# A change to a kernel

A Trainium2 kernel in raw Bass. Each change is traced through the code before it is run; then its result is given, and at the end why.

## The inputs

From the reference program:

~~~python
D_MODEL = 1024
BATCH = 1
SEQ = 256
DEPTH = 1
DEC_BATCH = 8
DEC_SEQ = 4
PAST_LEN = 2048
PAGE_SIZE = 128
HEAD_DIM = 64
NSA_HEADS = 8
NSA_KV_HEADS = 2
NSA_GROUP = NSA_HEADS // NSA_KV_HEADS
CMP_BLOCK = 32
CMP_STRIDE = 16
CMP_HIDDEN = 2 * HEAD_DIM
SEL_BLOCK = 64
N_SEL = 16
WINDOW = 512
FOX_HEADS = 8
D_FF = 3 * D_MODEL
CONV_W = 3
Q_BLOCK = 128
SEL_Q_BLOCK = 32
D_QA = NSA_HEADS * HEAD_DIM
D_KVA = NSA_KV_HEADS * HEAD_DIM
D_FOX = FOX_HEADS * HEAD_DIM
IN_SIZES = (D_QA, D_KVA, D_KVA, D_KVA, D_KVA, D_KVA, D_KVA, 3 * NSA_HEADS, D_FOX, D_FOX, D_FOX, FOX_HEADS, D_MODEL, D_MODEL)
D_IN = sum(IN_SIZES)
ATTN_SCALE = HEAD_DIM ** -0.5
FORGET_BIAS = 3.0
FORCED_SCORE = 1e6
NEG_INF = -1e30
TINY = 1e-30
EPS = 1e-6
kernel_name = 'nsa_fox_parallel_convffn_step'
~~~

The reference program's inputs, by name, type and shape:

~~~text
x_prompt: float32 [1, 256, 1024]
x_sample: float32 [8, 4, 1024]
cache_cmp_k: float32 [1, 160, 128, 2, 64]
cache_cmp_v: float32 [1, 160, 128, 2, 64]
cache_sel_k: float32 [1, 160, 128, 2, 64]
cache_sel_v: float32 [1, 160, 128, 2, 64]
cache_fox_k: float32 [1, 160, 128, 8, 64]
cache_fox_v: float32 [1, 160, 128, 8, 64]
cache_fox_logf: float32 [1, 160, 128, 8]
state_win_k: float32 [1, 8, 512, 2, 64]
state_win_v: float32 [1, 8, 512, 2, 64]
state_ffn_conv: float32 [1, 8, 2, 3072]
page_table: int32 [8, 16]
norm_attn_g: float32 [1, 1024]
w_in: float32 [1, 1024, 4896]
b_forget: float32 [1, 8]
q_norm_a_g: float32 [1, 64]
k_norm_cmp_g: float32 [1, 64]
k_norm_sel_g: float32 [1, 64]
k_norm_win_g: float32 [1, 64]
cmp_pe_k: float32 [1, 32, 64]
cmp_w1_k: float32 [1, 32, 64, 128]
cmp_b1_k: float32 [1, 128]
cmp_w2_k: float32 [1, 128, 64]
cmp_pe_v: float32 [1, 32, 64]
cmp_w1_v: float32 [1, 32, 64, 128]
cmp_b1_v: float32 [1, 128]
cmp_w2_v: float32 [1, 128, 64]
q_norm_b_g: float32 [1, 64]
k_norm_b_g: float32 [1, 64]
w_o_a: float32 [1, 512, 1024]
w_o_b: float32 [1, 512, 1024]
w_out: float32 [1, 1024, 1024]
norm_ffn_g: float32 [1, 1024]
w_up: float32 [1, 1024, 3072]
w_gate: float32 [1, 1024, 3072]
conv_w: float32 [1, 3, 3072]
conv_b: float32 [1, 3072]
w_down: float32 [1, 3072, 1024]
~~~

## The kernel

This version passes the check below. Parts that the changes do not touch are left out, as marked.

~~~python
from contextlib import ExitStack, contextmanager
import numpy as np
import concourse.bass as bass
from concourse import mybir
F32 = mybir.dt.float32
F32R = mybir.dt.float32r
I32 = mybir.dt.int32
U32 = mybir.dt.uint32
ALU = mybir.AluOpType
ACT = mybir.ActivationFunctionType
AX = mybir.AxisListType
P = 128
D = 1024
KD = D // P
SEQ = 256
QT = SEQ // P
DB, DS = 8, 4
NS = DB * DS
NTOK = SEQ + NS
PAST = 2048
PAGE = 128
HD = 64
NH = 8
NG = 2
NR = NH // NG
KVW = NG * HD
FW = NH * HD
CS = 16
NCH = PAST // CS
PCH = SEQ // CS
CH = 2 * HD
NSELB = PAST // 64
NSEL = 16
WIN = 512
FF = 3 * D
SLOTS = 16
EPS = 1e-6
NEG = -1e30
FAR = 1e35
TINY = 1e-30
MIN_NORMAL = 1.17549435e-38
SCALE = HD ** -0.5
NPOOL = (DB * (PAST // PAGE) * 5) // 4
(O_QA, O_CK, O_CV, O_SK, O_SV, O_WK, O_WV, O_NG, O_FQ, O_FK, O_FV, O_FF, O_GA, O_GB, D_IN) = np.cumsum(
    [0, FW, KVW, KVW, KVW, KVW, KVW, KVW, 3 * NH, FW, FW, FW, NH, D, D]).tolist()
ZW = O_GA
ZC = 356
NZC = ZW // ZC
ZQ = ZC // 4
CONST_GROUPS = {
    "base": ("ident", "headones", "upto", "eighth", "fold", "foldhalf", "rowhead", "tokenrow"),
    "prompt": ("pmask",),
    "alibi": ("pbias",),
    "cmp": ("pcbias", "pcmask", "chunkhead"),
    "nsa": ("wdist", "ndist", "cdist", "nslope"),
    "select": ("sdist", "sshift", "groupsum", "nsagroup", "before"),
    "fox": ("later", "nmask", "foxhead", "foxcum", "newupto", "foxbatch", "foxrowhead"),
}
def shape_constants():
    f = np.float32
    p = np.arange(P)
    parts = {}
    parts["ident"] = np.eye(P, dtype=f)
    parts["headones"] = (p[:, None] // HD == p[None, :] // HD).astype(f)
    s = np.arange(SEQ)
    parts["upto"] = (p[:, None] <= s[None, :]).astype(f)
    parts["later"] = (p[:, None] > p[None, :]).astype(f)
    dist = (np.arange(QT)[None, :, None] * P + p[:, None, None]) - s[None, None, :]
    head_slopes = np.exp2(-8.0 * np.arange(1, NH + 1) / NH)
    parts["pbias"] = np.where(dist[:, 1:] >= 0, -head_slopes[None, :, None] * dist[:, 1:], NEG).astype(f).reshape(P, -1)
    parts["pmask"] = np.where(dist[:, 1] >= 0, 0, NEG).astype(f)
    b4, h, t = p // 32, (p // DS) % NH, p % DS
    slot = np.arange(SLOTS)
    parts["sdist"] = (PAST + t[:, None, None] - (SLOTS * np.arange(32)[None, None, :] + slot[None, :, None])).astype(f).reshape(P, -1)
    w = WIN + t[:, None, None] - (4 * p[None, None, :] + np.arange(4)[None, :, None])
    parts["wdist"] = np.where(w <= WIN, w, FAR).astype(f).reshape(P, -1)
    key = np.arange(P)
    kb, kt = key // DS, key % DS
    new = np.zeros((P, 2, P), f)
    newm = np.zeros((P, 2, P), f)
    for half in range(2):
        ok = (kb[None, :] == half * 4 + b4[:, None]) & (kt[None, :] <= t[:, None]) & (key[None, :] < NS)
        new[:, half] = np.where(ok, t[:, None] - kt[None, :], FAR)
        newm[:, half] = np.where(ok, 0, NEG)
    parts["ndist"] = new.reshape(P, -1)
    by_pair = 32 * b4 + DS * h + t
    row_of = np.empty(P, int)
    row_of[32 * (h // 2) + 8 * b4 + DS * (h % 2) + t] = by_pair
    parts["nmask"] = newm[row_of].reshape(P, -1)
    parts["foxbatch"] = (row_of[:, None] == p[None, :]).astype(f)
    cdist = PAST + t[:, None] - (CS * key[None, :] + 2 * CS - 1)
    parts["cdist"] = np.where(key[None, :] < NCH - 1, cdist, FAR).astype(f)
    c = np.arange(PCH)
    pc = (np.arange(QT)[None, :, None] * P + p[:, None, None]) - (CS * c + 2 * CS - 1)[None, None, :]
    okc = (pc >= 0) & (c < PCH - 1)
    slopes = np.exp2(-8.0 * np.arange(1, NH + 1) / NH)
    parts["pcbias"] = np.where(okc[:, :, None, :], -slopes[None, None, :, None] * pc[:, :, None, :], NEG).astype(f).reshape(P, -1)
    parts["pcmask"] = np.broadcast_to(okc[:, :, None, :], (P, QT, NH, PCH)).astype(f).reshape(P, -1)
    parts["chunkhead"] = (p[:, None] // PCH == np.arange(FW)[None, :] // HD).astype(f)
    parts["sshift"] = (np.exp2(-8.0 * (h + 1) / NH)[:, None] * (32 * SLOTS * (p // 32))[None, :]).astype(f)
    parts["nslope"] = (-np.exp2(-8.0 * (h + 1) / NH)).astype(f)[:, None]
    parts["groupsum"] = ((b4[:, None] == b4[None, :]) & (h[:, None] // NR == h[None, :] // NR)
                         & (t[:, None] == t[None, :])).astype(f)
    parts["foxhead"] = (h[:, None] == np.arange(FW)[None, :] // HD).astype(f)
    parts["nsagroup"] = (h[:, None] // NR == np.arange(KVW)[None, :] // HD).astype(f)
    parts["rowhead"] = (h[:, None] == np.arange(NH)[None, :]).astype(f)
    nb = NSELB - 2
    parts["before"] = np.broadcast_to((np.arange(nb)[None, :] < np.arange(nb)[:, None]).astype(f).reshape(1, -1), (P, nb * nb))
    tok = np.zeros((P, 2, P), f)
    cum = np.zeros((P, 2, P), f)
    for half in range(2):
        same = (key[:, None] < NS) & (kb[:, None] == half * 4 + b4[None, :])
        tok[:, half] = same & (kt[:, None] == t[None, :])
        cum[:, half] = same & (kt[:, None] <= t[None, :])
# ... lines 115 to 221 left out
def stage_project(c, z, z_at, w, w_first, w_loaded, wh, wl, chunks):
# ... lines 223 to 230 left out
    with c.stage() as ctx:
# ... lines 232 to 313 left out
        def _(pe):
# ... lines 315 to 326 left out
            def turn_tails():
                pe.wait_ge(z_out[0], NZC - 1)
                pe.wait_ge(z_out[1], NZC - 1)
                for n, off in enumerate((O_CK, O_CV)):
                    for t in range(QT):
                        ins = nc.tensor.transpose(U[1][:, (n * QT + t) * P:(n * QT + t + 1) * P], z[:, t, off:off + KVW], c.k("ident"))
# ... lines 333 to 423 left out
        def _(act):
# ... lines 425 to 445 left out
            def root(group):
                act.wait_ge(sumsq, rank[group] + 1)
                lo, n = rs_at[group], sum(heads for _, heads in groups[group])
                nc.scalar.activation(rs[:, :, lo:lo + n], rs[:, :, lo:lo + n], ACT.Sqrt, scale=1.0 / HD, bias=c.eps[:, :]).then_inc(roots, 1)
            def queries(group, t):
# ... lines 451 to 455 left out
                for g in range(2):
# ... lines 457 to 459 left out
                    if t < 2:
                        dst = (c.qp if q == 0 else c.fqp)[rows, :, t * P:(t + 1) * P]
                        ins = nc.scalar.activation(dst, src, ACT.Copy, scale=gain)
                    elif q == 0:
                        ins = nc.scalar.activation(c.qb[rows, :, :].rearrange("p b (h t) -> p h b t", t=DS)[:, g * NR:(g + 1) * NR],
                                                   src[:, :, 0:NS].rearrange("p r (b t) -> p r b t", t=DS), ACT.Copy, scale=gain)
                    else:
                        for j in range(4):
                            for half in range(2):
                                lo = (j * 2 + half) * P
                                dst = c.fqb[rows, lo:lo + 160].rearrange("p (b x) -> p b x", x=40)[:, :, DS * g:DS * (g + 1)]
                                ins = nc.scalar.activation(dst, ps[rows, j * P + 16 * half:j * P + 16 * half + 16].rearrange("p (b t) -> p b t", t=DS), ACT.Copy, scale=gain)
# ... lines 472 to 476 left out
            def token_squares(t):
                n = x_rows[t]
                act.wait_ge(tokens_in[t], 16)
                nc.scalar.activation(xn[0:n, t, :], x[0:n, t, :], ACT.Square, scale=D ** -0.5, accum_out=ss[0:n, t:t + 1]).then_inc(squared[t], 1)
            def token_root(t):
                n = x_rows[t]
                act.wait_ge(squared[t], 1)
                nc.scalar.activation(ss[0:n, t:t + 1], ss[0:n, t:t + 1], ACT.Sqrt, bias=c.eps[0:n, :]).then_inc(root_ready, 1)
# ... lines 485 to 540 left out
        def _(dve):
# ... lines 542 to 571 left out
            def scale(group):
# ... lines 573 to 578 left out
                link(nc.vector.reciprocal(rs[:, :, lo:lo + heads], rs[:, :, lo:lo + heads]))
# ... lines 580 to 597 left out
            def normalise_tokens(t):
                n = x_rows[t]
                dve.wait_ge(root_ready, t + 1)
                link(nc.vector.reciprocal(ss[0:n, t:t + 1], ss[0:n, t:t + 1]))
                for half in range(2):
                    cols = slice(half * 512, (half + 1) * 512)
                    nc.vector.scalar_tensor_tensor(out=xn[0:n, t, cols], in0=x[0:n, t, cols], scalar=ss[0:n, t:t + 1], in1=c.pairs[3][0:n, cols],
                                                   op0=ALU.mult, op1=ALU.mult).then_inc(x_normed, 1)
            def low_tokens(g):
                dve.wait_ge(x_high, g + 1)
                ins = split_low(nc, x_part(c.fTl, g), x_bank(g), x_part(c.fTh, g))
                if g >= 4:
                    ins = nc.vector.tensor_copy(c.xsT[:, 4 * (g - 4):4 * (g - 4) + 4, :], x_bank(g))
                ins.then_inc(x_low, 1)
            nc.vector.memset(c.eps[:, :], EPS).then_inc(eps_ready, 1)
            dve.wait_ge(tokens_in[0], 16)
            nc.vector.tensor_tensor_reduce(xn[:, 0, :], x[:, 0, :], x[:, 0, :], 1.0 / D, 0.0, ALU.mult, ALU.add, ss[:, 0:1]).then_inc(squared[0], 1)
            dve.wait_ge(gain_spread, 1)
            normalise_tokens(0)
            normalise_tokens(1)
            for g in range(2):
                low_tokens(g)
            normalise_tokens(2)
            for g in range(2, 6):
                low_tokens(g)
            dve.wait_ge(high, 1)
            split_low(nc, first_half(wl[0], 1), first_half(w[0], 1), first_half(wh[0], 1)).then_inc(low, 1)
            for n in range(NZC):
                if n == 0:
                    split(1)
                sample_rows(n)
                if n == 5:
                    gain_keys("FK")
                if 0 < n < NZC - 1:
                    split(n + 1)
                if n == 2:
                    row_numbers()
                if n == 3:
                    dve.wait_ge(rows_moved, 1)
                    nc.vector.tensor_copy(c.quarter_row[:, :], U[7][:, 2 * P:2 * P + DB])
                if n == 3:
                    sum_squares("FQ")
                if n == 4:
                    sum_squares("FK")
                if n == 6:
                    sum_squares("QA")
                if n == 7:
                    sum_squares("KK")
                rows0(n)
                if n == 3:
                    scale("FQ")
                if n == 4:
                    scale("FK")
                if n == 6:
                    scale("QA")
                if n == 7:
                    scale("KK")
                    gain_keys("KK")
            for t in range(3):
                dve.wait_ge(keys_turned, max(t + 1, 2))
                bank = U[3] if t < 2 else U[5]
                nc.vector.tensor_copy(c.kT[:, :, t, :], bank[:, t % 2 * 2 * P:(t % 2 * 2 + 2) * P].rearrange("p (j n) -> p j n", j=2))
KEPT = [(O_SV, KVW), (O_WV, KVW), (O_NG, 3 * NH), (O_FV, FW), (O_FF, NH)]
def stage_prompt(c, z, chunks):
    nc, d = c.nc, c.d
    units = [(br, r) for r in range(NR) for br in ("sel", "win")] + [("fox", r) for r in range(NR)]
    U, N = len(units), 2 * NR
    part = lambda t: slice(0, P) if t == 0 else slice(P, P + SEQ)
    T_LAG, PV_LAG = 2, 3
    with c.stage() as ctx:
        s = [c.sb(f"prompt_logits{u}", [P, 2, P + SEQ], ctx=ctx) for u in range(3)]
# ... lines 669 to 674 stand in the diff
        qk, neg, probs, share_ready = c.sem("p_logits_ready"), c.sem("p_max_ready"), c.sem("p_probs_ready"), c.sem("p_shares_ready")
        normed, fox_normed = [c.sem(f"p_normed{t}") for t in range(QT)], c.sem("p_fox_normed1")
        turned, copied, pv = [c.sem(f"p_probs_turned{t}") for t in range(QT)], [c.sem(f"p_turned_copied{t}") for t in range(QT)], c.sem("p_pv_ready")
        nsa_out, fox_out, fox_bias = c.sem("p_nsa_out_ready"), c.sem("p_fox_out_ready"), c.sem("p_fox_bias_ready")
        parts_ready, fl_ready, logf_ready = c.sem("forget_parts_ready"), c.sem("forget_log_ready"), c.sem("logf_ready")
        w_high = c.sem("first_cmp_w1_high_ready")
        past_logf, past_logf_in = c.sb("past_logf", [P, DB, SLOTS, NH], ctx=ctx), c.sem("past_logf_in")
        block = ctx.enter_context(nc.Block())
        alibi = c.k("pbias").rearrange("p (h s) -> p h s", h=NH)
        both = c.pairs[2].rearrange("p (t r n) -> p t r n", t=QT, r=NR)
        logits = lambda m, t, j: c.ps[(0, 6)[j] + m % 2][:, part(t)]
        def bias_of(m, t, j):
            br, r = units[m]
            if br == "fox" and t == 0:
                return fox_first[:, 2 * r + j, :]
            return alibi[:, r + j * NR, (1 - t) * P:]
        @block.sync
        def _(sp):
            chunks.load_w1(sp, 0)
            for name, o in (("state_win_k", "s_win_k"), ("state_win_v", "s_win_v")):
                sp.dma_start(d[o][0, :, 0:WIN - DS].rearrange("b n g e -> b (n g e)"),
                             d[name][0, :, DS:WIN].rearrange("b n g e -> b (n g e)")).then_inc(c.stored, 16)
            for name, off, n in (("cmp_k", O_CK, KVW), ("cmp_v", O_CV, KVW), ("sel_k", O_SK, KVW), ("sel_v", O_SV, KVW),
                                 ("fox_k", O_FK, FW), ("fox_v", O_FV, FW), ("win_k", O_WK, KVW), ("win_v", O_WV, KVW), ("logf", O_FF, NH)):
                if name == "logf":
                    sp.wait_ge(logf_ready, 1)
                flat = "l b n g e -> (l b n) (g e)" if name != "logf" else "l b n g -> (l b n) g"
                sem = c.cmp_rows_out if name in ("cmp_k", "cmp_v") else c.stored
                sp.dma_start(d[f"p_{name}"].rearrange(flat).rearrange("(t p) e -> p t e", p=P), z[:, 0:2, off:off + n]).then_inc(sem, 16)
                if name[:3] == "win":
                    sp.dma_start(d[f"s_{name}"][0, :, WIN - DS:WIN].rearrange("b n g e -> b n (g e)"), z[0:NS, 2, off:off + n]).then_inc(c.stored, 16)
                else:
                    sp.dma_start(d[f"s_{name}"].rearrange(flat), z[0:NS, 2, off:off + n]).then_inc(c.stored, 16)
            c.n_stored = 2 + 9 + 7
            sp.wait_ge(c.stored, 16 * c.n_stored)
            sp.wait_ge(c.cmp_rows_out, 32)
        @block.gpsimd
        def _(pool):
            link = c.chain(pool, "gpsimd")
            def keep(off, at, n):
                nc.gpsimd.tensor_copy(c.kept[:, at:at + n], z[:, 2, off:off + n])
            def past_rows(b):
                nc.gpsimd.indirect_dma_start(past_logf[:, b].rearrange("p s h -> p (s h)"), None,
                                             d["cache_fox_logf"][0].rearrange("n (e s) h -> (n e) (s h)", s=SLOTS),
                                             bass.IndirectOffsetOnAxis(ap=c.eighth_row[:, b:b + 1], axis=0)).then_inc(past_logf_in, 16)
            def past_sums(half):
                by_pair = lambda x: x.rearrange("p b s (j h) -> p s j b h", h=2)
                by_row = lambda x: x.rearrange("p s (j b h) -> p s j b h", j=4, h=2)
                lf, after = past_logf[:, half * 4:half * 4 + 4], c.logf_after[:, half]
                pool.wait_ge(past_logf_in, 16 * DB)
                nc.gpsimd.memset(after[:, SLOTS - 1], 0.0)
                nc.gpsimd.tensor_copy(by_row(after[:, SLOTS - 2:SLOTS - 1]), by_pair(lf[:, :, SLOTS - 1:SLOTS]))
                link(nc.gpsimd.tensor_tensor(by_row(after[:, 0:SLOTS - 2]), by_pair(lf[:, :, 1:SLOTS - 1]), by_pair(lf[:, :, 2:SLOTS]), ALU.add))
                step = 2
                while step < SLOTS - 1:
                    link(nc.gpsimd.tensor_tensor(after[:, 0:SLOTS - 1 - step], after[:, 0:SLOTS - 1 - step], after[:, step:SLOTS - 1], ALU.add))
                    step *= 2
                total = c.logf_total[:, half].rearrange("p (s x) -> p s x", s=1)
                link(nc.gpsimd.tensor_tensor(by_row(total), by_row(after[:, 0:1]), by_pair(lf[:, :, 0:1]), ALU.add))
            def normalise(m):
                pool.wait_ge(share_ready, m + 1)
                x = s[m % 3][:, :, part(1)]
                nc.gpsimd.tensor_tensor(x, x, bcast(den[m % 3][:, 1, :], 2, SEQ), ALU.mult).then_inc(normed[1], 1)
            def fox_bias_first():
                pool.wait_ge(cum_out, 1)
                pool.wait_ge(c.prompt_in, 32)
                nc.gpsimd.tensor_tensor(fox_first[:, :, :], bcast(c.k("pmask")[:, P:], 1, NH), bcast(cq[:, 0, :], 2, P), ALU.add).then_inc(fox_bias, 1)
            def fox_bias_second(r):
                pool.wait_ge(neg, 4 * (2 * r + 2))
                nc.gpsimd.tensor_tensor(alibi[:, r:NH:NR, :], bcast(c.k("pmask"), 1, 2), bcast(cq[:, 1, 2 * r:2 * r + 2], 2, SEQ), ALU.add).then_inc(fox_bias, 1)
            pieces = [(off, at, n) for (off, n), (at, _) in zip(KEPT, c.kept_at.values())]
# ... lines 746 to 768 left out
        def _(pe):
            up = c.k("upto")
            lf = z[:, :, O_FF:O_FF + NH]
            def scores(m):
                br, r = units[m]
                if m >= 2:
                    pe.wait_ge(neg, 4 * (m - 1))
                if br == "fox":
                    for j in range(2):
                        for t in range(QT):
                            for kt in range(t + 1):
                                nc.tensor.matmul(logits(m, t, j)[:, kt * P:(kt + 1) * P], neg_cq[:, kt, 2 * r + j:2 * r + j + 1].to_broadcast([P, P]),
                                                 c.k("ident"), is_transpose=True, start=(t == 0), stop=False, skip_group_check=True)
                for t in range(QT):
                    for j in range(2):
                        rows = slice(j * HD, (j + 1) * HD)
                        q, k = (c.fqp, c.fkT[rows, r, 0:t + 1, :]) if br == "fox" else (c.qp, c.kT[rows, 0 if br == "sel" else 1, 0:t + 1, :])
                        ins = nc.tensor.matmul(logits(m, t, j), q[rows, r, t * P:(t + 1) * P], k, start=br != "fox", stop=True, skip_group_check=True)
                ins.then_inc(qk, 1)
            def turn(m):
                for t in range(QT):
                    if t and units[m][0] == "fox":
                        pe.wait_ge(fox_normed, m - N + 1)
                    else:
                        pe.wait_ge(normed[t], m + 1)
                    if m:
                        pe.wait_ge(copied[t], m)
                    for j in range(2):
                        for kt in range(t + 1):
                            at = (j * (t + 1) + kt) * P
                            ins = nc.tensor.transpose(c.ps[3 - t][:, at:at + P], s[m % 3][:, j, (t + kt) * P:(t + kt + 1) * P], c.k("ident"))
                    ins.then_inc(turned[t], 1)
            def cumulate():
                x = c.ps[3][:, 0:2 * NH]
                pe.wait_ge(logf_ready, 2)
                nc.tensor.matmul(x[:, 0:NH], up[:, 0:P], lf[:, 0], start=True, stop=True)
                nc.tensor.matmul(x[:, NH:2 * NH], up[:, P:2 * P], lf[:, 0], start=True, stop=False)
                nc.tensor.matmul(x[:, NH:2 * NH], up[:, 0:P], lf[:, 1], start=False, stop=True).then_inc(cum_ready, 1)
            def values(m):
                br, r = units[m]
                if br == "sel" and r:
                    pe.wait_ge(nsa_out, r)
                if br == "fox":
                    pe.wait_ge(nsa_out, NR)
                    if r:
                        pe.wait_ge(fox_out, r)
                for t in range(QT):
                    pe.wait_ge(copied[t], m + 1)
                    for kt in range(t + 1):
                        for j in range(2):
                            off = {"sel": O_SV, "win": O_WV, "fox": O_FV + r * P}[br] + j * HD
                            ins = nc.tensor.matmul(both[j * HD:(j + 1) * HD, t, r, :], z[:, kt, off:off + HD], pT[m % 2][:, j, t + kt, :],
                                                   start=(br != "win" and kt == 0), stop=(br != "sel" and kt == t), skip_group_check=True)
                ins.then_inc(pv, 1)
            for n in range(U + PV_LAG):
                if n < U:
                    scores(n)
                if n == 1:
                    cumulate()
                if n == T_LAG:
                    pe.wait_ge(cum_out, 2)
                if T_LAG <= n < U + T_LAG:
                    turn(n - T_LAG)
                if n == U + PV_LAG - 1:
                    pe.wait_ge(neg, 4 * U)
                    for b in range(2):
                        pe.wait_ge(chunks.raw_in[b], 16)
                    chunks.turn(0, lambda k, x: c.ps[x])
                if n >= PV_LAG:
                    values(n - PV_LAG)
        @block.scalar
        def _(act):
            def exponentials(m):
                for t in range(QT):
# ... lines 843 to 849 stand in the diff
                    act.wait_ge(pv, m - 1)
                nc.scalar.activation(pT[m % 2][:, :, 1:3, :], c.ps[2][:, :].rearrange("p (j k n) -> p j k n", j=2, k=2), ACT.Copy).then_inc(copied[1], 1)
            def first_weights(q):
                act.wait_ge(chunks.load[0], 4 * 16)
                split_high(nc, chunks.eighths(chunks.w1h, q), chunks.eighths(chunks.w1[0], q)).then_inc(w_high, 1)
            def fox_rows_out(r):
                act.wait_ge(pv, N + r + 1)
                nc.scalar.activation(c.obp[:, r, :].rearrange("p (t n) -> p t n", t=QT), both[:, :, r, :], ACT.Copy).then_inc(fox_out, 1)
            act.wait_ge(parts_ready, 1)
            nc.scalar.activation(c.forget_abs[:, :, :], c.forget_abs[:, :, :], ACT.Exp, scale=-1.0).then_inc(fl_ready, 1)
            act.wait_ge(fl_ready, 1)
            nc.scalar.activation(c.forget_abs[:, :, :], c.forget_abs[:, :, :], ACT.Ln, bias=1.0).then_inc(fl_ready, 1)
            for n in range(U + PV_LAG):
                if n < U:
                    exponentials(n)
                if T_LAG <= n < U + T_LAG:
                    take_turned(n - T_LAG)
                if n >= N + PV_LAG:
                    fox_rows_out(n - N - PV_LAG)
                if U <= n < U + EARLY:
                    first_weights(n - U)
        @block.vector
        def _(dve):
            link = c.chain(dve, "vector")
            def forget_parts():
                ff = z[:, :, O_FF:O_FF + NH]
                link(nc.vector.tensor_tensor(ff, ff, bcast(c.forget_bias[:, :], 1, 3), ALU.add))
                link(nc.vector.tensor_scalar(c.forget_min[:, :, :], ff, 0.0, None, ALU.min))
                link(nc.vector.tensor_scalar(c.forget_abs[:, :, :], ff, -1.0, None, ALU.mult))
                nc.vector.tensor_tensor(c.forget_abs[:, :, :], c.forget_abs[:, :, :], ff, ALU.max).then_inc(parts_ready, 1)
            def forget_logs():
                ff = z[:, :, O_FF:O_FF + NH]
                dve.wait_ge(fl_ready, 2)
                nc.vector.tensor_tensor(ff, c.forget_min[:, :, :], c.forget_abs[:, :, :], ALU.subtract).then_inc(logf_ready, 1)
                dve.wait_ge(logf_ready, 1)
                nc.vector.tensor_scalar(c.neglf[:, :, :], ff, -1.0, None, ALU.mult).then_inc(logf_ready, 1)
            def take_logits(m):
                br, r = units[m]
                dve.wait_ge(qk, m + 1)
                if m >= 3:
                    dve.wait_ge(turned[0], m - 2)
                    dve.wait_ge(turned[1], m - 2)
                if br == "fox":
                    dve.wait_ge(fox_bias, 2 + r)
                for t in range(QT):
                    for j in range(2):
                        nc.vector.tensor_tensor_reduce(s[m % 3][:, j, part(t)], logits(m, t, j), bias_of(m, t, j), -1.0, FAR, ALU.add, ALU.min,
                                                       nm[m % 3][:, t, j:j + 1]).then_inc(neg, 1)
            def shares(m):
# ... lines 899 to 905 stand in the diff
                    link(nc.vector.reciprocal(x, x))
                    gates = z[:, 0:QT, O_NG:O_NG + 3 * NH].rearrange("p t (h b) -> p t h b", b=3)[:, :, r:NH:NR, 1 if br == "sel" else 2]
                    nc.vector.tensor_tensor(x, x, gates, ALU.mult).then_inc(share_ready, 1)
            def normalise(m):
                dve.wait_ge(share_ready, m + 1)
                for t in range(QT if units[m][0] == "fox" else 1):
                    x = s[m % 3][:, :, part(t)]
                    nc.vector.tensor_tensor(x, x, bcast(den[m % 3][:, t, :], 2, (t + 1) * P), ALU.mult).then_inc(fox_normed if t else normed[0], 1)
            def take_turned(m):
                dve.wait_ge(turned[0], m + 1)
                if m >= 2:
                    dve.wait_ge(pv, m - 1)
                nc.vector.tensor_copy(pT[m % 2][:, :, 0, :], c.ps[3][:, 0:2 * P].rearrange("p (j n) -> p j n", j=2)).then_inc(copied[0], 1)
            def low_weights(q):
                dve.wait_ge(w_high, q + 1)
                split_low(nc, chunks.eighths(chunks.w1l[0], q), chunks.eighths(chunks.w1[0], q), chunks.eighths(chunks.w1h, q))
            def nsa_rows_out(r):
                dve.wait_ge(pv, 2 * r + 2)
                to = slice(r % 2 * HD, (r % 2 + 1) * HD)
                for g in range(NG):
                    ins = nc.vector.tensor_copy(c.oap[to, 2 * g + r // 2, :].rearrange("p (t n) -> p t n", t=QT), both[g * HD:(g + 1) * HD, :, r, :])
                ins.then_inc(nsa_out, 1)
            forget_parts()
            dve.wait_ge(c.prompt_in, 32)
            for n in range(U + T_LAG):
                if n < U:
                    take_logits(n)
                if n == 0:
                    forget_logs()
                if n == 1:
                    dve.wait_ge(cum_ready, 1)
                    nc.vector.tensor_copy(cq[:, :, :], c.ps[3][:, 0:2 * NH].rearrange("p (t h) -> p t h", t=QT)).then_inc(cum_out, 1)
                    nc.vector.tensor_scalar(neg_cq[:, :, :], c.ps[3][:, 0:2 * NH].rearrange("p (t h) -> p t h", t=QT), -1.0, None, ALU.mult).then_inc(cum_out, 1)
                if n == U + T_LAG - 1:
                    low_weights(0)
                if n >= T_LAG:
                    take_turned(n - T_LAG)
                if n == U + T_LAG - 1:
                    low_weights(1)
                if 1 <= n <= U:
                    shares(n - 1)
                    normalise(n - 1)
                if 4 <= n < 4 + N and n % 2 == 0:
                    nsa_rows_out((n - 4) // 2)
ND = DB * NCH
NB = 4
J = CS // 2
class ChunkInputs:
    def __init__(self, c, ctx, z_at):
        self.c = c
        self.raw = c.stream[0:NB]
        shape, at_k = [P, 2 * CS, CH], 8 * NH * SEQ
        self.w1 = [c.at("cmp_w1_k", shape, F32, at_k), c.nc.alloc_sbuf_tensor_at("cmp_w1_v", shape, F32, offset=z_at)]
        self.w1l = [c.at("cmp_w1_low_k", shape, F32R, at_k), c.nc.alloc_sbuf_tensor_at("cmp_w1_low_v", shape, F32R, offset=z_at)]
        self.w1h = c.in_big("cmp_w1_high", shape, F32R, 0)
        self.w2 = [c.sb(f"cmp_w2_{x}", [P, NG, KVW], ctx=ctx) for x in "kv"]
        self.b1 = c.sb("cmp_b1", [P, 2], ctx=ctx)
        self.pe_rows = c.sb("cmp_pe_rows", [2 * CS, 2, HD], ctx=ctx)
        self.pe_in = c.sem("cmp_pe_rows_in")
        self.kgain = c.sb("cmp_k_gain", [P, 1], ctx=ctx)
        self.tails = c.sb("prompt_chunks_turned", [P, 2, CS, 2 + PCH], ctx=ctx)
        self.raw_in = [c.sem(f"chunk_rows_in{u}") for u in range(NB)]
        self.load = [c.sem(f"cmp_weights_in_{x}") for x in "kv"]
        self.w2z, self.w2_in = c.sem("cmp_w2_zeroed"), c.sem("cmp_w2_in")
    def gather(self, m):
        c, nc = self.c, self.c.nc
        table = c.d[f"cache_cmp_{'kv'[m // DB]}"][0].rearrange("n (e s) g h -> (n e) (s g h)", s=CS)
        b = m % DB
        nc.gpsimd.indirect_dma_start(self.raw[m % NB][:, :], None, table,
                                     bass.IndirectOffsetOnAxis(ap=c.eighth_row[:, b:b + 1], axis=0)).then_inc(self.raw_in[m % NB], 16)
    def eighths(self, x, q):
        return x[:, :, :].rearrange("p (a s) h -> p a s h", a=2)[:, :, 4 * q:4 * q + 4, :]
    def turn(self, k, bank):
        G, q = divmod(k, 4)
        for b in range(2):
            for i in range(4):
                s = 4 * q + i
# ... lines 983 to 990 left out
    def load_small(self, sp):
# ... lines 992 to 994 left out
        for n, x in enumerate("kv"):
            with c.nc.allow_non_contiguous_dma(reason="one bias column"):
# ... lines 997 to 1004 left out
NGR = 4
# ... lines 1006 to 1010 left out
def stage_compress(c, chunks, z_at):
# ... lines 1012 to 1015 left out
    with c.stage() as ctx:
# ... lines 1017 to 1027 left out
        bias = c.sb("cmp_bias", [P, 2], ctx=ctx)
        cmp_consts_in = c.sem("cmp_constants_in")
        load_consts = c.constants("cmp", ctx, cmp_consts_in)
        bc = c.sb("prompt_cmp_logits", [P, QT * NH, PCH], ctx=ctx)
        vh = c.sb("prompt_cmp_v_by_head", [P, FW], ctx=ctx)
        hrep = c.sb("prompt_hidden_by_head", [P, NG, P], ctx=ctx)
        pcT = c.sb("prompt_cmp_probs_turned", [P, QT, P], ctx=ctx)
        kd = c.sb("prompt_cmp_k_by_group", [P, NG, PCH], ctx=ctx)
        ksq = c.sb("cmp_k_squares", [P, ND + PCH], ctx=ctx)
        mx = c.sb("prompt_cmp_max", [P, QT * NH], ctx=ctx)
# ... lines 1038 to 1048 left out
        bank = lambda k, x: c.ps[2 * (k % 2) + x]
# ... lines 1050 to 1091 left out
        def _(pe):
# ... lines 1093 to 1146 left out
            for k in range(NSTEP):
# ... lines 1148 to 1161 left out
                if (G, q) == (NGR + 2, 0):
                    pe.wait_ge(kd_ready, 2)
                    pe.wait_ge(vh_ready, 2)
                    for t in range(QT):
# ... lines 1166 to 1169 left out
                if (G, q) == (NGR + 3, 0):
                    pe.wait_ge(pp, 1)
                    for t in range(QT):
# ... lines 1173 to 1185 left out
        def _(act):
# ... lines 1187 to 1199 left out
            def gelu(G):
                for g in range(NG):
# ... lines 1202 to 1207 left out
                    nc.scalar.activation(hT[G % 2][g][:, 0:cols(G)], c.ps[4 + g][:, 0:cols(G)], ACT.Gelu_apprx_tanh,
                                         bias=bias[:, G // NGR:G // NGR + 1]).then_inc(hid, 1)
            evacuate(0)
            for k in range(NSTEP):
# ... lines 1212 to 1220 left out
                if (G, q) == (NGR + 1, 2):
                    act.wait_ge(kss_out, 3)
                    nc.scalar.activation(ksq[:, :], ksq[:, :], ACT.Sqrt, scale=1.0 / HD, bias=c.eps[:, :]).then_inc(krt_ready, 1)
                if (G, q) == (NGR + 2, 2):
                    act.wait_ge(pmax, 1)
                    nc.scalar.activation(bc[:, :, :], bc[:, :, :], ACT.Exp).then_inc(pexp, 1)
        @block.vector
        def _(dve):
# ... lines 1229 to 1250 left out
            def key_norm(i):
                w = slice(ND, ND + PCH) if i == 0 else slice((i - 1) * P, i * P)
                dve.wait_ge(krt_ready, 1)
                link(nc.vector.reciprocal(ksq[:, w], ksq[:, w]))
# ... lines 1255 to 1258 left out
            for k in range(NSTEP):
# ... lines 1260 to 1267 left out
                if q == 3 and G % NGR == 0:
                    dve.wait_ge(used, 4 * G + 4)
                    nc.vector.tensor_tensor(bias[:, n:n + 1], c.ps[4][:, PEC:PEC + 1], b1[:, n:n + 1], ALU.add).then_inc(bias_ready, 1)
# ... lines 1271 to 1290 left out
                if (G, q) == (NGR + 2, 1):
                    dve.wait_ge(pl, 1)
                    link(nc.vector.tensor_tensor(flat, c.ps[7][:, 0:QT * NH * PCH], c.k("pcbias"), ALU.add))
                    link(nc.vector.tensor_reduce(mx[:, :], bc[:, :, :], AX.X, ALU.max))
                    nc.vector.tensor_tensor(bc[:, :, :], bc[:, :, :], bcast(mx[:, :], 2, PCH), ALU.subtract).then_inc(pmax, 1)
                if (G, q) == (NGR + 2, 3):
# ... lines 1297 to 1299 left out
                    link(nc.vector.tensor_scalar(mx[:, :], mx[:, :], TINY, None, ALU.max))
                    link(nc.vector.reciprocal(mx[:, :], mx[:, :]))
                    link(nc.vector.tensor_tensor(mx[:, :].rearrange("p (t h) -> p t h", t=QT), mx[:, :].rearrange("p (t h) -> p t h", t=QT),
                                                 c.png[:, :, 0:3 * NH:3], ALU.mult))
                    nc.vector.tensor_tensor(bc[:, :, :], bc[:, :, :], bcast(mx[:, :], 2, PCH), ALU.mult).then_inc(pp, 1)
                if (G, q) == (NGR + 3, 0):
                    dve.wait_ge(ppt, 1)
                    nc.vector.tensor_copy(pcT[:, :, :], c.ps[7][:, 0:QT * P].rearrange("p (t n) -> p t n", t=QT)).then_inc(ppc, 1)
# ... lines 1308 to 1316 left out
def decode_steps():
    fox = lambda half, *units: [("keys", "fox", half, i) for i in units]
    nsa = lambda half, *units: [("keys", "nsa", half, u) for u in units]
    probs = lambda half, *chunks: [("probs", "fox", half, i) for i in chunks]
    vals = lambda half, *units: [("vals", "fox", half, i) for i in units]
    fold = lambda job, half, b: [("fold", job, half, b)]
    nsa_probs = lambda half, *chunks: [("probs", "nsa", half, i) for i in chunks]
# ... lines 1324 to 1334 left out
    gates = lambda n, x: [("gates", "both", n, x)]
    start = (fox(0, 0) + [("sums", "both", 0, 0)] + fox(0, 1, 2) + rows + fox(0, 3, 4) + new("nsa", 0) + new("fox", 0) + fox(0, 5) + exps("cmp", 0, 0)
             + fox(0, 6) + norm(0) + fox(0, 7, 8) + score(0) + fox(0, 9) + select(0, 0) + fox(0, 10) + select(0, 1) + fox(0, 11) + nsa(0, 0) + select(0, 2)
             + fox(0, 12) + select(0, 3) + fox(0, 13) + exps("win", 0, 0) + select(0, 4) + fox(0, 14) + select(0, 5) + fox(0, 15) + nsa(0, 1, 2)
             + exps("fox", 0, 1, 2) + nsa(0, 3) + exps("fox", 0, 3, 4) + probs(0, 1) + exps("fox", 0, 0) + nsa(0, 4) + probs(0, 2))
    middle = (vals(0, 0) + probs(0, 3, 4) + vals(0, 1) + probs(0, 0) + vals(0, 2) + fox(1, 0) + vals(0, 3) + exps("sel", 0, 0, 1) + fox(1, 1) + exps("sel", 0, 2, 3)
# ... lines 1341 to 1345 left out
              + vals(0, 15) + exps("fox", 1, 1, 2) + select(1, 3) + probs(1, 1) + exps("fox", 1, 3, 4) + exps("win", 1, 0) + select(1, 4) + probs(1, 2) + exps("fox", 1, 0)
              + fold("fox", 0, 3) + select(1, 5))
    end = (vals(1, 0) + merge("fox", 0) + probs(1, 3, 4) + nsa(1, 1) + out("fox", 0) + vals(1, 1) + probs(1, 0) + nsa(1, 2) + vals(1, 2) + nsa(1, 3) + vals(1, 3)
           + nsa(1, 4) + vals(1, 4) + fold("fox", 1, 0) + nsa_probs(1, 0, 1) + vals(1, 5) + exps("sel", 1, 0, 1, 2) + nsa_probs(1, 2) + vals(1, 6) + exps("sel", 1, 3, 4)
           + nsa_probs(1, 3, 4) + vals(1, 7) + nsa_probs(1, 5, 6) + vals(1, 8) + fold("fox", 1, 1) + nsa_probs(1, 7) + split(0) + nsa_vals(1, 0) + split(1) + vals(1, 9)
           + gates(0, 0) + branch(0) + nsa_vals(1, 1) + vals(1, 10) + gates(0, 1) + branch(1) + nsa_vals(1, 2) + gates(1, 0) + vals(1, 11) + nsa_vals(1, 3) + fold("nsa", 1, 0)
           + merge("nsa", 1) + vals(1, 12) + out("nsa", 1) + fold("fox", 1, 2) + gates(1, 1) + vals(1, 13) + vals(1, 14) + vals(1, 15) + fold("fox", 1, 3)
           + merge("fox", 1) + split(2) + out("fox", 1))
    return start + middle + end
def has_products(step):
    kind, job, _, i = step
    return kind in ("keys", "vals", "fold", "new", "score", "sums") or (kind == "probs" and (i < 3 if job == "nsa" else i == 0))
def decode_order(steps):
    order, pending = [], None
    for step in steps:
        if step[0] in ("keys", "probs", "out"):
# ... lines 1362 to 1372 left out
def decode_ring():
    return [step for step in decode_steps() if step[0] in ("keys", "vals") or step[:2] + step[3:] == ("probs", "nsa", 2)]
def window(item):
    return item[1] == "nsa" and (item[0] == "probs" or item[0] == "keys" and item[3] == 0)
# ... lines 1377 to 1391 left out
def stage_decode(c):
# ... lines 1393 to 1400 left out
    items = [(step, x) for step in steps for x in range({"keys": 4, "probs": 1, "out": 1}.get(step[0], 0))]
    first = {step: t for t, (step, x) in reversed(list(enumerate(items)))}
    engine = [engine_of(step[0], step[1], step[3], x) for step, x in items]
    copies = [engine[:t + 1].count(engine[t]) for t in range(len(items))]
    before_gates = sum(1 for step, x in items if steps.index(step) < steps.index(("gates", "both", 0, 0)))
# ... lines 1406 to 1419 left out
    with c.stage() as ctx:
# ... lines 1421 to 1437 left out
        den = c.sb("nsa_sums", [P, 2, 3], ctx=ctx)
# ... lines 1439 to 1452 left out
        nm = c.sb("fox_negmax", [P, 2], ctx=ctx)
# ... lines 1454 to 1469 left out
        window_in = {(kind, half): c.sem(f"window_{kind}_in{half}") for kind in ("keys", "probs") for half in range(2)}
# ... lines 1471 to 1473 left out
        bank = lambda t: c.ps[bank_of[t]]
# ... lines 1475 to 1501 left out
        def _(pool):
            for n in range(6, len(ring)):
                if n == ring.index(("vals", "fox", 1, 1)) + R:
                    pool.wait_ge(turned, last_turn(("probs", "fox", 1, 4)))
                    load_gates(c, pool, c.gates1, c.gates1_in, 0)
                if n == ring.index(("keys", "nsa", 1, 4)) + R + 1:
                    pool.wait_ge(products, done[last_key])
                    load_gates(c, pool, c.gates, c.gates_in, P)
# ... lines 1510 to 1517 left out
        def _(pe):
# ... lines 1519 to 1652 left out
            def nsa_values(step):
                _, _, half, b = step
                for i in range(3, 8):
                    t = first["probs", "nsa", half, i]
# ... lines 1657 to 1671 left out
            def new_values(half):
                t = first["probs", "fox", half, 0]
# ... lines 1674 to 1681 left out
            def fox_values(step):
                _, _, half, i = step
                b, k = divmod(i, 4)
                t = first["probs", "fox", half, k + 1]
# ... lines 1686 to 1696 left out
            for act, step in order:
# ... lines 1698 to 1709 left out
                elif kind == "probs":
# ... lines 1711 to 1721 left out
                elif kind == "gates":
                    gate_products(half, i)
        def take_turned(eng, step, e, copy):
# ... lines 1725 to 1735 left out
            if kind == "probs" and engine[first[step]] == e:
# ... lines 1737 to 1746 left out
                if half:
                    eng.wait_ge(products, done["vals", "nsa", 0, 3] if i > 2 else done["probs", "nsa", 0, i])
# ... lines 1749 to 1751 left out
        def _(act):
            copy = lambda a, b: nc.scalar.activation(a, b, ACT.Copy)
            def soften(br, half, i):
                if br == "fox":
                    act.wait_ge(fox_shift, half + 1)
                    x = FL[:, (4 * i - 4) * P:4 * i * P] if i else FL[:, SLOTS * P:]
                    nc.scalar.activation(x, x, ACT.Exp, bias=nm[:, half:half + 1], accum_out=fden[:, half, i:i + 1]).then_inc(fox_exp, 1)
# ... lines 1759 to 1761 left out
                x, sums = L[br][:, :], {"accum_out": den[:, half, col:col + 1]} if br == "win" else {}
                if br == "sel":
                    x, sums = L[br][:, (4 * i - 4) * P:4 * i * P] if i else L[br][:, SLOTS * P:], {"accum_out": selden[:, half, i:i + 1]}
                nc.scalar.activation(x, x, ACT.Exp, bias=mx[:, half, col:col + 1], **sums).then_inc(exps[br], 1)
            for what, step in order:
# ... lines 1767 to 1774 left out
                elif kind == "split":
                    arrived_at, high, raw = ((c.gates1_in, c.gates1_high, c.gates1), (c.gates_in, c.gates_high, c.gates), (c.wo_in, c.wo_high, c.wo))[i]
                    if i == 0:
                        act.wait_ge(turned, last_turn(("probs", "nsa", 1, 7)))
# ... lines 1779 to 1784 left out
        def _(dve):
# ... lines 1786 to 1790 left out
            def sums():
                after = c.logf_after
                dve.wait_ge(c.fox_in, 16)
                for half in range(2):
                    link(nc.vector.tensor_tensor(after[:, half], after[:, half], bcast(c.ps[6][:, half * 32:half * 32 + 32], 1, SLOTS), ALU.add))
                    if half == 0:
                        bias(0, 0)
# ... lines 1798 to 1805 left out
            def bias(half, k):
# ... lines 1807 to 1811 left out
            def take_new_fox(half):
                if half:
                    dve.wait_ge(turned, last_turn(("probs", "fox", 0, 0)))
# ... lines 1815 to 1819 left out
            def take_fox(half, k):
                if half and k == 0:
                    dve.wait_ge(turned, last_turn(("probs", "fox", 0, 4)))
# ... lines 1823 to 1825 left out
                if k == 3:
                    dve.wait_ge(fox_maxed, half + 1)
                    dve.wait_ge(fox_taken, 5 * half + 5)
                    nc.vector.tensor_reduce(nm[:, half:half + 1], fpm[:, :], AX.X, ALU.max, negate=True).then_inc(fox_shift, 1)
            def take(dst, dist, src):
                return nc.vector.scalar_tensor_tensor(out=dst, in0=dist, scalar=c.k("nslope"), in1=src, op0=ALU.mult, op1=ALU.add)
            def take_new_nsa(half):
                nd = c.k("ndist")[:, half * P:(half + 1) * P]
                dve.wait_ge(nsa_in, 16)
                if half:
                    dve.wait_ge(turned, last_turn(("probs", "nsa", 0, 7)))
# ... lines 1837 to 1842 left out
            def normalise(half):
                dve.wait_ge(exps["cmp"], half + 1)
                pc, s = L["cmp"], den[:, half, 0:1]
                link(nc.vector.scalar_tensor_tensor(out=pc[:, :], in0=pc[:, :], scalar=MIN_NORMAL, in1=pc[:, :], op0=ALU.is_ge, op1=ALU.mult))
                link(nc.vector.tensor_reduce(s, pc[:, :], AX.X, ALU.add))
                link(nc.vector.tensor_scalar(s, s, TINY, None, ALU.max))
                link(nc.vector.reciprocal(s, s))
# ... lines 1850 to 1866 left out
                    link(nc.vector.tensor_tensor(flat, flat, c.k("before"), ALU.mult))
# ... lines 1868 to 1901 left out
            def merge_nsa(half):
                p5, co = c.ps[5], coef[:, half, :]
                dve.wait_ge(exps["sel"], PIECES * (half + 1))
                link(nc.vector.tensor_reduce(den[:, half, 1:2], selden[:, half, :], AX.X, ALU.add))
                link(nc.vector.tensor_scalar(den[:, half, 1:3], den[:, half, 1:3], TINY, None, ALU.max))
                link(nc.vector.reciprocal(den[:, half, 1:3], den[:, half, 1:3]))
                link(nc.vector.tensor_tensor(co[:, 1:3], co[:, 1:3], den[:, half, 1:3], ALU.mult))
# ... lines 1909 to 1915 left out
            def merge_fox(half):
                s = dn[:, half:half + 1]
                link(nc.vector.tensor_reduce(s, dnp[:, half, :], AX.X, ALU.add))
                link(nc.vector.tensor_scalar(s, s, TINY, None, ALU.max))
                link(nc.vector.reciprocal(s, s))
# ... lines 1921 to 1945 left out
            for act, step in order:
# ... lines 1947 to 1956 left out
                if kind == "split":
                    low, raw, high = ((c.gates1_low, c.gates1, c.gates1_high), (c.gates_low_here, c.gates, c.gates_high), (c.wo_low_here, c.wo, c.wo_high))[i]
# ... lines 1959 to 1972 left out
                if (kind, job) == ("keys", "fox") and i % 4 == 2 and (half, i) != (1, 14):
                    bias(*divmod(4 * half + i // 4 + 1, 4))
# ... lines 1975 to 1993 left out
def stage_merge(c, h, hTh, hTl, ffn):
# ... lines 1995 to 1998 left out
    with c.stage() as ctx:
        wg1_at = -(-nc.sbuf_base // 32) * 32
        wg = [c.gates, c.sb("w_gates1", [P, 2, KD, P], ctx=ctx)]
# ... lines 2002 to 2033 left out
        in_turn = [("gates", 0), ("gates", 1), ("wo", 0), ("gates", 2)] + [x for n in range(1, KD) for x in (("wo", n), ("gates", n + 2)) if x[1] < KD]
# ... lines 2035 to 2045 left out
        def _(sp):
            for n in range(1, KD):
# ... lines 2048 to 2053 left out
                if n + 2 < KD:
                    if n > 2:
                        sp.wait_ge(w_low, split_done["gates", n])
# ... lines 2057 to 2074 left out
        def _(pe):
# ... lines 2076 to 2088 left out
            def gate_products(n):
                u = n % 2
                pe.wait_ge(w_low, split_done["gates", n])
# ... lines 2092 to 2156 left out
        def _(act):
# ... lines 2158 to 2197 left out
            for tiles in ((0, 2), (1,)):
                for t in tiles:
                    act.wait_ge(sq, (0, 2, 1).index(t) + 1)
                    nc.scalar.activation(ss[0:rows[t], t:t + 1], ss[0:rows[t], t:t + 1], ACT.Sqrt, bias=c.eps[0:rows[t], :]).then_inc(root, 1)
# ... lines 2202 to 2206 left out
        def _(dve):
# ... lines 2208 to 2211 left out
            def low_weights(kind, n):
                u, (w, high, low) = n % 2, {"gates": (wg, wgh, wgl), "wo": (wo, woh, wol)}[kind]
                if (kind, n) == ("gates", 2):
# ... lines 2215 to 2231 left out
            low_weights("gates", 2)
            for n in range(KD):
                if n + 1 < KD:
                    low_weights("wo", n + 1)
                if n + 3 < KD:
                    low_weights("gates", n + 3)
# ... lines 2238 to 2271 left out
            for i, t in enumerate((0, 2)):
                dve.wait_ge(root, i + 1)
                link(nc.vector.reciprocal(ss[0:rows[t], t:t + 1], ss[0:rows[t], t:t + 1]))
# ... lines 2275 to 2286 left out
            link(nc.vector.reciprocal(ss[:, 1:2], ss[:, 1:2]))
# ... lines 2288 to 2311 left out
def stage_ffn(c, h, hTh, hTl, ffn):
# ... lines 2313 to 2319 left out
    with c.stage() as ctx:
# ... lines 2321 to 2355 left out
        def _(sp):
# ... lines 2357 to 2367 left out
            for t in range(QT):
# ... lines 2369 to 2378 left out
        def _(pe):
            def down(f, start, rows_done=None):
                for t in range(QT):
# ... lines 2382 to 2532 left out
def build(nc, dram, widths):
    with ExitStack() as ctx:
# ... lines 2535 to 2538 left out
        banks = ctx.enter_context(nc.psum_tensor("banks", [P, 8 * 512], F32))
        c.ps = [banks[:, i * 512:(i + 1) * 512] for i in range(8)]
# ... lines 2541 to 2551 left out
        c.gates = c.at("w_gates0", [P, 2, KD, P], F32, 0)
# ... lines 2553 to 2574 left out
        with ExitStack() as mid:
# ... lines 2576 to 2582 left out
            c.png = c.sb("prompt_branch_gates", [P, QT, 3 * NH], ctx=mid)
# ... lines 2584 to 2645 left out
~~~

## The check

Each version is built for the chip and then run in the instruction-level simulator with its race detector on. The run must end, and the outputs must be finite and agree with the reference within bounds. A version can fail by a data race, a semaphore race, a deadlock, NaN or inf, wrong values, a read of memory that it has not written, or a refusal by the build. The simulator fills memory that was never written with NaN and refuses most reads of bytes that still belong to an earlier tile.

## Change 1, to the kernel above

~~~diff
--- before.py
+++ after.py
@@ -669,6 +669,7 @@
         pT = [c.sb(f"prompt_probs_turned{u}", [P, 2, 3, P], ctx=ctx) for u in range(2)]
         nm = [c.sb(f"prompt_negmax{u}", [P, QT, 2], ctx=ctx) for u in range(3)]
         den = [c.sb(f"prompt_sums{u}", [P, QT, 2], ctx=ctx) for u in range(3)]
+        raw_den = lambda m: c.ps[3][:, 2 * P + 2 * QT * (m % 3):2 * P + 2 * QT * (m % 3 + 1)].rearrange("p (t j) -> p t j", t=QT)
         cq, neg_cq = (c.sb(f"prompt_{x}cumlogf", [P, QT, NH], ctx=ctx) for x in ("", "neg_"))
         fox_first = c.sb("fox_bias_first_tile", [P, NH, P], ctx=ctx)
         cum_ready, cum_out = c.sem("cum_ready"), c.sem("cum_copied")
@@ -843,7 +844,7 @@
                     for j in range(2):
                         act.wait_ge(neg, 4 * m + 2 * t + j + 1)
                         x = s[m % 3][:, j, part(t)]
-                        nc.scalar.activation(x, x, ACT.Exp, scale=-1.0, bias=nm[m % 3][:, t, j:j + 1], accum_out=den[m % 3][:, t, j:j + 1]).then_inc(probs, 1)
+                        nc.scalar.activation(x, x, ACT.Exp, scale=-1.0, bias=nm[m % 3][:, t, j:j + 1], accum_out=raw_den(m)[:, t, j:j + 1]).then_inc(probs, 1)
             def take_turned(m):
                 act.wait_ge(turned[1], m + 1)
                 if m >= 2:
@@ -899,7 +900,7 @@
                 br, r = units[m]
                 x = den[m % 3][:, :, :]
                 dve.wait_ge(probs, 4 * m + 4)
-                link(nc.vector.tensor_scalar(x, x, TINY, None, ALU.max))
+                link(nc.vector.tensor_scalar(x, raw_den(m), TINY, None, ALU.max))
                 if br == "fox":
                     nc.vector.reciprocal(x, x).then_inc(share_ready, 1)
                 else:
~~~

### Trace

1. The diff, in order.
 - Hunk 1 adds `raw_den(m)`, a view of `c.ps[3]` at columns 256 + 4*(m % 3), 4 fp32 wide, shaped [P, 2, 2].
 - Hunk 2 moves the `accum_out` of `exponentials` from SBUF `den[m % 3]` to that view, so ScalarE now writes PSUM bank 3.
 - Hunk 3 makes the clamp in `shares` read `raw_den(m)` and write `den[m % 3]`.
 - No semaphore, wait or increment changes.

2. Shapes and bounds. With m % 3 = 0, 1, 2 the columns are 256..259, 260..263 and 264..267, all inside the 512 columns of the bank. `rearrange("p (t j) -> p t j", t=QT)` gives j = 2, the shape of `x`. `raw_den(m)[:, t, j:j + 1]` is [P, 1] fp32. No access leaves the bank.

3. Legality. ScalarE writes a 4-byte dtype to PSUM, and the clamp has one PSUM input and an SBUF output. The Trainium skill's PSUM page permits both. GpSimd still reads only SBUF `den` in its `normalise`, so no PSUM operand reaches it.

4. Is `raw_den` written before the clamp reads it? Each unit m raises `probs` four times, one per (t, j), and `dve.wait_ge(probs, 4 * m + 4)` stands before the clamp. All four columns exist by then. `den` is written by the clamp, then read by the reciprocal behind `link`. The read is covered.

5. Is slot reuse covered? `exponentials(3)` rewrites columns 256..259 after `neg` reaches 13 and beyond. Those increments come from `take_logits(3)`, on VectorE after `shares(0)`, whose results passed through `share_ready`, and `take_logits(3)` itself waits `turned[0]` and `turned[1]` for 1, which follow the normalising of unit 0. The clamp read of unit 0 is finished by then.

6. Who else uses bank 3? `turn(m)` transposes into `c.ps[3 - t]`, so t = 0 writes bank 3, columns 0..255. `cumulate` writes bank 3, columns 0..15. VectorE `take_turned` reads bank 3, columns 0..255, and the `cq` and `neg_cq` copies read columns 0..15. The columns are disjoint from 256..267, but the bank and all four quadrants are the same. The question is whether ScalarE's writes are ordered against these accesses.

7. First trips. TensorE issues `scores(0)`, `scores(1)`, then `cumulate`, which waits `logf_ready` at 2. That count comes from VectorE `forget_logs`, after `take_logits(0)` was issued. ScalarE `exponentials(0)` waits only `neg` at 1..4, also from `take_logits(0)`. `cumulate` has no wait on `probs`, and `exponentials(0)` has none on `cum_ready` or `logf_ready`. So the bank 3 matmuls and the bank 3 accumulator writes of unit 0 are ordered by nothing. `exponentials(1)` is likewise not ordered with the `cq` and `neg_cq` copies.

8. Middle trip, n = 5. TensorE does `scores(5)`, then `turn(3)`, which waits `normed[0]` at 4 and `copied[0]` at 3. `normed[0]` at 4 comes from VectorE's `normalise(3)`, in its iteration n = 4, and needs `probs` at 16, the exponentials of unit 3. ScalarE then runs `exponentials(4)` and `exponentials(5)`, which wait `neg` at 17..24. `neg` 21..24 needs `qk` at 6, raised by `scores(5)`, which precedes `turn(3)`. Nothing makes `turn(3)` wait for those exponentials or makes them wait for `turned[0]` at 4. The bank 3 transposes can run alongside the accumulator writes.

9. VectorE side, same trip: `take_turned(3)` is issued after `take_logits(5)`, waits `turned[0]` at 4, and copies from bank 3. `exponentials(5)` starts from `neg` 21 and does not wait `copied[0]`. This pair too is unordered. In the last trips, `exponentials(11)` against `turn(9)` shows the same shape.

10. Does disjointness of columns close this? The Trainium skill's PSUM page says that two engines on one bank and quadrant at once collide whichever columns they touch, and that guarding must be by bank and quadrant. Here all 128 partitions are used by both sides. The kernel shows the same discipline elsewhere: `values` waits `nsa_out` and `fox_out` before writing other r columns of `both`.

11. Could the matmul start flag of `cumulate` spoil sums? It clears written-bits, not data, and ScalarE's values are unaffected, so no wrong value arises from it. No wait was added, so no new deadlock exists.

12. Weighing. Bounds, operand rules, read-after-write and slot reuse hold. The fault is bank 3 shared by ScalarE writes, TensorE writes and VectorE reads with no ordering, met first around `cumulate` and again at every overlap of `turn(n - 2)` with `exponentials(n)`. The forecast is a PSUM bank conflict reported as a data race.

Verdict before the run: it fails with a data race (chance of passing: 5 in 100).

### Result

The version failed with a data race.

~~~text
PsumBankConflict: PSUM bank conflict (core 0): PE WRITE(banks) and the earlier Activation WRITE(banks) both use PSUM bank 3, partitions 0-31, and nothing orders them: the earlier instruction is Activation instruction #89 and engine PE is only synchronized with Activation instructions through #85.
Prior Instruction I-1808 : ACT Activation wait:S[p_max_ready]>=4 out=[dt.float32@prompt_logits0_set+512:[[768, 128], [1, 256]], dt.float32@banks_set+1795:[[4096, 128], [1, 1]]] in=[dt.float32@prompt_logits0_set+512:[[768, 128], [1, 256]], dt.float32@prompt_negmax0_set+3:[[4, 128], [1, 1]], -1, 0] func=ActivationFunctionType.Exp  update:S[p_probs_ready]++1
Current Instruction I-1482 :  PE Matmult wait:S[logf_ready]>=2 out=[dt.float32@banks_set+1536:[[4096, 128], [1, 8]]] in=[dt.float32@z_set+2840:[[8544, 128], [1, 8]], dt.float32@consts_base_set+256:[[873, 128], [1, 128]]] start_tensor_calc=True stop_tensor_calc=True tile_size=(128, 128) tile_position=(0, 0) 
~~~

## Trying a fix

Step 7 found this: Matmult I-1482 of `cumulate`, waiting only `logf_ready`, meets Activation I-1808 (#89, unit 0's last sum at `banks` column 1795) in bank 3; PE knows Activation through #85. The repair must also order the pairs of steps 8 and 9.

~~~diff
--- before.py
+++ after.py
@@ -788,4 +788,5 @@
                 ins.then_inc(qk, 1)
             def turn(m):
+                pe.wait_ge(probs, 4 * min(m + 2, U))
                 for t in range(QT):
                     if t and units[m][0] == "fox":
@@ -803,4 +804,5 @@
                 x = c.ps[3][:, 0:2 * NH]
                 pe.wait_ge(logf_ready, 2)
+                pe.wait_ge(probs, 4)
                 nc.tensor.matmul(x[:, 0:NH], up[:, 0:P], lf[:, 0], start=True, stop=True)
                 nc.tensor.matmul(x[:, NH:2 * NH], up[:, P:2 * P], lf[:, 0], start=True, stop=False)
@@ -841,4 +843,6 @@
         def _(act):
             def exponentials(m):
+                if m:
+                    act.wait_ge(share_ready, m)
                 for t in range(QT):
                     for j in range(2):
~~~

`cumulate` now follows unit 0's sums and `turn(m)` those of unit m + 1. `share_ready` at m puts the earlier turn, its copy, the `cq` copies and the clamp before `exponentials(m)`. The added waits form no cycle: shares of unit m - 1 need only earlier exponentials, and the last count is capped at 4 * U. The remaining risk is that transposes start between a sum and its clamp, though starting clears written-bits, not data. Chance of passing: 86 in 100.

The patched version passed the check.

The run confirms that the three waits order every access it met to bank 3 and end in no deadlock; the patched version was not run on a chip. The patch cures the fault and keeps the sums in PSUM. It gives up the overlap of `exponentials(m)` with the bank 3 transposes of `turn(m - 2)`, their copy and the clamp of unit m - 1, and it holds all of `turn(m - 1)` until `exponentials(m)` is done. Two sentences of the try are too wide. Of the earlier turn, `share_ready` at m covers only the t = 0 transposes, the ones in bank 3. The shares of unit m - 1 need more than earlier exponentials: on VectorE they also follow `take_logits(m)` and `take_turned(m - 2)`, and so `turn(m - 2)`, but none of these waits for `exponentials(m)`, so there is still no cycle. No run tested any of the three waits alone.

## Why change 1 failed

The rule that decides the case comes from the Trainium skill's PSUM page and goes by bank and 32-partition quadrant. Before the change ScalarE put the sums into SBUF `den`, so `exponentials` needed no order against bank 3.

A chip can be harmed: the page measured a TensorE write against a ScalarE write at disjoint columns (on one host) raising `PSUM_COLLISION`, with the ScalarE write mostly dropped. A dropped write would leave a wrong softmax sum. Whether the two overlap in a given execution on a chip was not measured.

The trace in hindsight. The forecast was right. Step 7 decided it, and step 10 supplied the bank-and-quadrant rule.

One sentence of step 8 is too wide: `turn(3)` does wait for `exponentials(4)` before its t = 1 transposes, through `copied[1]` at 3, which ScalarE's `take_turned(2)` raises after `exponentials(4)`. Those transposes write bank 2; the t = 0 transposes into bank 3 come before that wait, so the step's conclusion about bank 3 stands.

The list of step 6 leaves out one VectorE read of bank 3, the clamp of hunk 3. The clamp of unit m - 1 was not ordered against `exponentials(m)`, which waits only for `neg`; the patched version's wait on `share_ready` orders that pair too.

The failing run settles only the `cumulate` pair. The overlaps of steps 8 and 9, and that of `exponentials(1)` with the `cq` copies, follow from the printed waits, but no run reported them. The patched version orders them as well.

To carry over. When an accumulator output moves from SBUF into spare columns of a PSUM bank, list every other engine's access to that bank in the same quadrants and find what orders each one; disjoint columns do not separate engines in the same bank and quadrant.
